# A change to a kernel

A Trainium2 kernel in raw Bass. Each change is traced through the code before it is run; then its result is given, and at the end why.

## The inputs

From the reference program:

~~~python
D_MODEL = 1024
BATCH = 1
SEQ = 1024
DEPTH = 1
DEC_BATCH = 8
DEC_SEQ = 8
PAST_LEN = 1024
PAGE_SIZE = 128
D_CONV = D_MODEL // 2
CONV_WIDTH = 3
N_HEADS = 8
HEAD_DIM = 64
D_ATT = N_HEADS * HEAD_DIM
D_FF = 4 * D_MODEL
Q_BLOCK = 128
RMS_EPS = 1e-6
SB_BIAS_INIT = -8.0
SPLIT_POINTS = (D_CONV, 2 * D_CONV, 3 * D_CONV,
                3 * D_CONV + D_ATT, 3 * D_CONV + 2 * D_ATT, 3 * D_CONV + 3 * D_ATT,
                3 * D_CONV + 3 * D_ATT + D_MODEL)
D_IN = 3 * D_CONV + 3 * D_ATT + 2 * D_MODEL
kernel_name = "hybrid_shortconv_stickbreaking_step"
_drawn_inputs = setup_inputs
def setup_inputs(seed: int = 0) -> dict:
    key = jax.random.key(seed)
    ks = jax.random.split(key, 20)
    n_pages = PAST_LEN // PAGE_SIZE
    n_used = DEC_BATCH * n_pages
    n_pool = n_used + n_used // 4
    f32 = jnp.float32
    x_prompt = jax.random.normal(ks[0], (BATCH, SEQ, D_MODEL), f32)
    x_sample = jax.random.normal(ks[1], (DEC_BATCH, DEC_SEQ, D_MODEL), f32)
    cache_k = jax.random.normal(ks[2], (DEPTH, n_pool, PAGE_SIZE, N_HEADS, HEAD_DIM), f32)
    cache_v = jax.random.normal(ks[3], (DEPTH, n_pool, PAGE_SIZE, N_HEADS, HEAD_DIM), f32)
    state_conv = jax.random.normal(ks[4], (DEPTH, DEC_BATCH, CONV_WIDTH - 1, D_CONV), f32)
    page_table = jax.random.permutation(ks[5], n_pool)[:n_used].astype(jnp.int32).reshape(DEC_BATCH, n_pages)
    norm1_w = 1.0 + 0.02 * jax.random.normal(ks[6], (DEPTH, D_MODEL), f32)
    w_in = jax.random.normal(ks[7], (DEPTH, D_MODEL, D_IN), f32) * D_MODEL ** -0.5
    conv_w = jax.random.normal(ks[8], (DEPTH, CONV_WIDTH, D_CONV), f32) * CONV_WIDTH ** -0.5
    w_proj_conv = jax.random.normal(ks[9], (DEPTH, D_CONV, D_MODEL), f32) * D_CONV ** -0.5
    w_proj_attn = jax.random.normal(ks[10], (DEPTH, D_ATT, D_MODEL), f32) * D_ATT ** -0.5
    att_bias = SB_BIAS_INIT + 0.1 * jax.random.normal(ks[16], (DEPTH, N_HEADS), f32)
    w_out = jax.random.normal(ks[11], (DEPTH, D_MODEL, D_MODEL), f32) * D_MODEL ** -0.5
    norm2_w = 1.0 + 0.02 * jax.random.normal(ks[12], (DEPTH, D_MODEL), f32)
    w_up = jax.random.normal(ks[13], (DEPTH, D_MODEL, D_FF), f32) * D_MODEL ** -0.5
    w_down = jax.random.normal(ks[14], (DEPTH, D_FF, D_MODEL), f32) * D_FF ** -0.5
    norm_f_w = 1.0 + 0.02 * jax.random.normal(ks[15], (D_MODEL,), f32)
    return {"x_prompt": x_prompt, "x_sample": x_sample, "cache_k": cache_k, "cache_v": cache_v,
            "state_conv": state_conv, "page_table": page_table, "norm1_w": norm1_w, "w_in": w_in,
            "conv_w": conv_w, "w_proj_conv": w_proj_conv, "w_proj_attn": w_proj_attn,
            "att_bias": att_bias, "w_out": w_out,
            "norm2_w": norm2_w, "w_up": w_up, "w_down": w_down, "norm_f_w": norm_f_w}
def setup_inputs(seed=0):
    import zlib
    import numpy as np
    out = dict(_drawn_inputs(seed))
    spreads = {}
    factors = {'cache_k': 5.94,
     'cache_v': 4.694,
     'w_proj_attn': 4.687,
     'att_bias': 8.0,
     'norm2_w': 3.39,
     'norm_f_w': 2.846}
    for name, (base, spread) in spreads.items():
        noise = np.random.default_rng([zlib.crc32(name.encode()), seed]).standard_normal(out[name].shape)
        drawn = base * np.exp(spread * noise) if base else spread * noise
        out[name] = __import__('jax').numpy.asarray(drawn.astype(out[name].dtype))
    for name, factor in factors.items():
        out[name] = (out[name] * factor).astype(out[name].dtype)
    return out
~~~

## The kernel

This version passes the check below. Parts that the changes do not touch are left out, as marked.

~~~python
from contextlib import ExitStack
import collections
import concourse.bass as bass
from concourse import mybir
F32 = mybir.dt.float32
F32R = mybir.dt.float32r
I32 = mybir.dt.int32
ALU = mybir.AluOpType
ACT = mybir.ActivationFunctionType
P = 128
EPS = 1e-6
Z_MAX = 40.0
MASKED = -1e30
Q, K, V, C, U, B = range(6)
GRAN = 4
N_CONST = 2
N_COLS_IN = 6
N_EARLY, N_STEPS = 5, 78
CONV_STEPS = 7
def ds(start, size):
    return bass.ds(start, size)
def hybrid_layer(nc, x_prompt, x_sample, cache_k, cache_v, state_conv, page_table, norm1_w, w_in, conv_w,
                 w_proj_conv, w_proj_attn, att_bias, w_out, norm2_w, w_up, w_down, norm_f_w,
                 y_prompt, y_sample, k_prompt, v_prompt, conv_prompt, k_sample, v_sample, conv_sample):
    _, SEQ, D = x_prompt.shape
    NSEQ, NEW, _ = x_sample.shape
    _, N_POOL, PAGE, NH, HD = cache_k.shape
    N_PAGES = page_table.shape[1]
    DC = state_conv.shape[3]
    D_FF = w_up.shape[2]
    SMP = NSEQ * NEW
    NTOK = SEQ + SMP
    KT = D // P
    NB = SEQ // P
    NPAIR = NH * HD // P
    PAST = N_PAGES * PAGE
    KEYS = PAST + SMP
    NQ = D_FF // D
    NITER = NSEQ // 2
    assert PAGE == P and 2 * HD == P and DC == NPAIR * P and NB == 8 and PAST == 8 * P and 2 * NEW * NSEQ == P
    CH = [(0, 364), (364, 728), (728, NTOK)]
    COL = {Q: 3 * DC, K: 3 * DC + D // 2, V: 3 * DC + D, C: DC, U: 2 * DC, B: 0}
    COL_GC, COL_GA = 3 * DC + 3 * NH * HD, 3 * DC + 3 * NH * HD + D
# ... lines 44 to 54 left out
    def rows(w):
        return w.rearrange("o (k p) n -> p (o k) n", p=P)
    win, wpc, wpa, wo, wup, wdn = map(rows, (w_in, w_proj_conv, w_proj_attn, w_out, w_up, w_down))
    ctx = ExitStack()
    with ctx:
        cursor = [(nc.sbuf_base + 31) // 32 * 32]
        def place(name, shape, dt, at=None):
            size = 4
            for n in shape[1:]:
                size *= n
            off = cursor[0] if at is None else at
            if at is None:
                cursor[0] += (size + 31) // 32 * 32
            return nc.alloc_sbuf_tensor_at(name, shape, dt, offset=off)
# ... lines 69 to 75 left out
        N_OLD = 2 * NSEQ
        N_END = 2 + 2 * NSEQ
        AT_CW = NPAIR * N_OLD
        AT_W2 = AT_CW + 3 * NPAIR
        N_COL = AT_W2 + KT
        cols = place("cols", [P, N_COL - AT_CW], F32)
# ... lines 82 to 89 left out
        WIDE = KT * NTOK
# ... lines 91 to 97 left out
        br = place("br", [P, WIDE], F32)
# ... lines 99 to 105 left out
        CW = 364
# ... lines 107 to 109 left out
        CWB = -(-4 * CW // 32) * 32
        XIN = r4 + 4 * NTOK + CWB
# ... lines 112 to 115 left out
        END = max(XIN + 4 * (NB + 1) * P, r4 + 4 * CWB + 4 * NTOK, r4 + 8 * NTOK)
        assert END <= nc.sbuf_usable_end
        gb = [place(f"gb{s}", [P, NTOK], F32, r3 + s * 4 * NTOK) for s in range(KT)]
        gates = nc.dram_tensor("gates", [2 * KT, P, NTOK], F32, kind="Internal").ap()
        NY = 3
# ... lines 121 to 128 left out
        NV = 2 + SEQ + NSEQ * (2 + NEW)
        NZ, NT = 4, 2
        kh = place("kh", [P, NTOK], F32R)
        vcu = place("vcu", [P, NV], F32)
# ... lines 133 to 146 left out
        TILE = 4 * NEW
# ... lines 148 to 159 left out
        def f32(t):
            return t.bitcast(F32)
        def blocks(t, n=P):
            return t.rearrange("p (k n) -> p k n", n=n)
        ps = ctx.enter_context(nc.psum_tensor("ps", [P, 8 * 512], F32))
        X_BANK = [2 + 2 * (b % 3) for b in range(NB + 1)]
        def bank(b, a=0, e=512):
            return ps[:, b * 512 + a:b * 512 + e]
        ZB, TURN, AVB = 3, 5, 7
        SUM = (2, 7)
        credits = []
        def sem(name, credit=0):
            s = ctx.enter_context(nc.semaphore(name))
            if credit:
                credits.append((s, credit))
            return s
# ... lines 176 to 201 left out
        cols_in, cols_turned, cols_made = sem("cols_in"), sem("cols_turned"), sem("cols_made")
        pad_made, conv_step = sem("pad_made"), sem("conv_step")
        ends_made, ends_turned, end_rows_made, ends_out = (sem(n) for n in ("ends_made", "ends_turned", "end_rows_made", "ends_out"))
        page_in = [sem(f"page_in{s}") for s in range(4)]
# ... lines 206 to 230 left out
        f_turned, f_squared, f_root, f_rec, y_made = (sem(n) for n in ("f_turned", "f_squared", "f_root", "f_rec", "y_made"))
        y_out = [sem(f"y_out{s}") for s in range(NY)]
        UNITS = 2 * NB
        UNIT = [(h, t) for top in range(NB - 1, 0, -2) for h in range(2) for t in (top, top - 1)]
        def width(u):
            return (UNIT[u][1] + 1) * P
        def groups(u):
            n = width(u) // P
            return [(a, min(a + GRAN, n)) for a in range(0, n, GRAN)]
        def has(u):
            return 0 <= u < UNITS
        def is_pair_end(u):
            return has(u) and u % 2 == 1
        order = []
        def unit_slot(i, n, fill):
            if has(n + 1):
                order.append(("logits", i, n + 1))
            if has(n):
                order.append(("softplus", i, n))
            if has(n - 1):
                order.append(("suffix", i, n - 1))
            if has(n - 3):
                order.extend(("low", i, n - 3, j) for j in range(len(groups(n - 3))))
            if has(n + 1):
                order.append(("cap", i, n + 1))
            if has(n - 1):
                order.append(("weights", i, n - 1))
            if is_pair_end(n - 4):
                order.append(("out", i, n - 4))
            fill()
            if is_pair_end(n - 3):
                order.extend(("av", i, n - 3, j) for j in range(len(groups(n - 3))))
            if has(n - 2):
                order.extend(("turn", i, n - 2, j) for j in range(len(groups(n - 2))))
        FIRST, LAST = 2, UNITS + 3
        TAIL = UNITS - 1
        N_LATE = 8
        AHEAD = 0.95
        def work(n):
            return 4 * P + sum(width(u) for u in (n + 1, n - 1, n - 2, n - 3) if has(u))
        def nothing():
            pass
        def head_pair(i):
            dense = iter([(k, c) for k in range(6) for c in range(3)])
            late, taps = [], []
            upto = TAIL - 1
            total = sum(work(n) for n in range(FIRST, upto + 1))
            def dense_step():
                order.append(("dense", i, *next(dense)))
            def dense_halves(n):
                if taps:
                    order.append(taps.pop(0))
                seen = sum(work(m) for m in range(FIRST, n + 1))
                while n >= FIRST and len(late) < 2 * N_LATE and seen * 2 * N_LATE >= (len(late) + 1) * total * AHEAD:
                    half = len(late) % 2
                    chunk = next(dense) if half == 0 else late[-1][2:]
                    late.append((("first_half", "second_half")[half], i, *chunk))
                    if late[-1][0] == "first_half" and chunk == (B, 1):
                        order.extend(taps)
                        taps.clear()
                    order.append(late[-1])
                    if late[-1][0] == "first_half" and chunk == (B, 0):
                        taps.extend(("conv", i, w) for w in range(3))
            for n in range(5):
                dense_step()
                if i:
                    unit_slot(i - 1, TAIL + n, nothing)
            dense_step()
            dense_step()
            order.append(("k_out", i, 0))
            unit_slot(i, -1, nothing)
            dense_step()
            order.extend([("k_out", i, 1), ("k_out", i, 2)])
            unit_slot(i, 0, nothing)
            dense_step()
            order.append(("v_out", i, 0))
            unit_slot(i, 1, nothing)
            dense_step()
            order.extend([("v_out", i, 1), ("v_out", i, 2)])
            for n in range(FIRST, upto + 1):
                unit_slot(i, n, lambda: dense_halves(n))
            assert next(dense, None) is None and not taps
        N_GATE = 2 * 3 * 2 * KT
        gate_half = iter([("gate", t, c, half) for t in range(2 * KT) for c in range(3) for half in range(2)])
        def gate_chunk():
            order.append(next(gate_half))
            order.append(next(gate_half))
        for i in range(NPAIR):
            head_pair(i)
        for n in range(TAIL, LAST + 1):
            gate_chunk()
            unit_slot(NPAIR - 1, n, nothing)
        order.append(("p1_end",))
        order.extend(("load", "k", 0, g) for g in range(GRAN))
        BEGIN = 2 * (LAST + 1 - TAIL) + 3
        starts = [BEGIN, BEGIN + 10, BEGIN + 27, BEGIN + 44]
        chain = [starts[1], starts[2], starts[3], starts[3] + 17]
        beside = collections.defaultdict(list)
        for j in range(NITER):
            for t in range(4 * GRAN):
                h = starts[j] + (t // 2 if j == 0 else t)
                beside[h].append(("page", j, t))
# ... lines 333 to 337 left out
        for j in range(NITER):
# ... lines 339 to 341 left out
            at = chain[j]
            beside[at].extend([("s_new", j), ("s_cap", j)])
            beside[at + 1].append(("s_softplus", j))
            beside[at + 2].append(("s_suffix", j))
# ... lines 346 to 358 left out
        for h in range(2 * (LAST + 1 - TAIL), N_GATE):
            order.append(next(gate_half))
            order.extend(beside.pop(h, ()))
        assert not beside
        S_TURNS = [e for e in order if e[0] in ("page", "s_turn_w", "s_new", "s_out")]
        s_no = {e: n for n, e in enumerate(S_TURNS)}
        TURNS = [e for e in order if e[0] in ("k_out", "v_out", "turn")]
        turn_no = {e: n for n, e in enumerate(TURNS)}
        W_TURNS = [e for e in order if e[0] == "turn"]
        w_no = {e: n for n, e in enumerate(W_TURNS)}
        AVS = [e for e in order if e[0] == "av"]
        av_no = {e: n for n, e in enumerate(AVS)}
        assert UNITS % NZ == 0
        def both_turned(u, j):
            return av_no[("av", u[0], u[1] | 1, j)]
        N_DENSE = 18
        P1_DENSE = NPAIR * N_DENSE
        def chunk_read(eng, i, k, c):
            if k in (V, C):
                eng.wait_ge(dense_copied, i * 6 + 3 * (k - V) + c + 1)
            else:
                eng.wait_ge(dense_free, i * 12 + 3 * (k if k < V else k - 2) + c + 1 + 3)
        def bank_free(eng, i, k, c):
            if k == Q:
                eng.wait_ge(dense_free, i * 12 + c + 1)
            else:
                chunk_read(eng, i, k - 1, c)
        def by_dve(t):
            return t % 2 == 1
        def kct_copied(eng, j, t):
            if by_dve(t):
                eng.wait_ge(kct_dve, j * (2 * GRAN) + (t + 1) // 2)
            else:
                eng.wait_ge(kct_act, j * (2 * GRAN) + t // 2 + 1)
        def kct_free(eng, j, t):
            group = j * GRAN + t // GRAN
            if group >= 2:
                eng.wait_ge(logits_done, group - 1)
        def key_use(j):
            return 0 if j == 0 else 2 * j - 1
        def value_use(j):
            return 2 * NITER - 1 if j == NITER - 1 else 2 * j + 2
        def gate_no(e):
            return 3 * e[1] + e[2]
        def apart(eng):
            eng.sem_inc(passed, 1)
        def p1_over(eng):
            eng.wait_ge(o_made, NPAIR * NB)
            eng.wait_ge(dense_free, 12 * NPAIR + 3)
            eng.wait_ge(turned_used, len(AVS))
            for s in range(2):
                eng.wait_ge(stage_out[s], 48 * NPAIR + 1)
        block = ctx.enter_context(nc.Block())
        @block.sync
        def _(sp_):
            def weight_tile(slot, views, wait):
                sp_.wait_ge(w_split, wait)
                apart(sp_)
                dst = blocks(raw[slot])
                for half, view in enumerate(views):
                    sp_.dma_start(dst[:, half * 4:half * 4 + 4, :], view).then_inc(raw_in[slot], 16)
            def halves(w, k0, col):
                return [w[:, k0 + 4 * s:k0 + 4 * s + 4, ds(col, P)] for s in range(2)]
            sp_.dma_start(w1b[:, :], norm1_w.to_broadcast([P, D])).then_inc(w1_in, 16)
            for b in range(0, NB, 2):
                sp_.dma_start(blocks(xr, D)[:, b:b + 2, :], xp[:, b:b + 2, :]).then_inc(x_in[b // 2], 16)
            sp_.dma_start(xr[0:SMP, NB * D:(NB + 1) * D], xs).then_inc(x_in[NB // 2], 16)
            def store_rows(i, tile, j):
                s = (3 * (tile == V) + j) % 2
                sp_.wait_ge(stage_made, i * 6 + 3 * (tile == V) + j + 1)
                apart(sp_)
                prompt, sample = kv_out[tile]
                if j < 2:
                    sp_.dma_start(prompt[:, j * GRAN:(j + 1) * GRAN, ds(i * P, P)], blocks(stage[s])).then_inc(stage_out[s], 16)
                else:
                    sp_.dma_start(sample[:, ds(i * P, P)], stage[s][0:SMP, 0:P]).then_inc(stage_out[s], 16)
            def in_tile(n):
                if n < 6 * NPAIR:
                    i, k = n // 6, n % 6
                    weight_tile(n % 2, halves(win, 0, i * P + COL[k]), n + 1)
                elif n < 6 * NPAIR + 2 * KT:
                    f, k = divmod(n - 6 * NPAIR, 2)
                    weight_tile(n % 2, halves(win, 0, f * P + (COL_GC, COL_GA)[k]), n + 1)
                else:
                    f = n - 6 * NPAIR - 2 * KT
                    weight_tile(n % 2, [wpc[:, 0:4, ds(f * P, P)], wpa[:, 0:4, ds(f * P, P)]], n + 1)
            def page_group(j, g, src, use):
                numbers = [sp_.value_load(pages[0:1, ds(j * (2 * N_PAGES) + g * GRAN + n, 1)]) for n in range(GRAN)]
                for n, page in enumerate(numbers):
                    sp_.dma_start(cache[g][:, n * NPAIR * P:(n + 1) * NPAIR * P].rearrange("p (o n) -> p o n", o=1),
                                  src[ds(page, 1), :, :].rearrange("o p n -> p o n")).then_inc(page_in[g], 16)
            def gate_store(t):
                sp_.wait_ge(gate_free, 3 * t + 3)
                apart(sp_)
                sp_.dma_start(gates[t], gst[t % 2][:, :]).then_inc(gate_out[t % 2], 16)
            in_tile(Q)
            in_tile(K)
            for e in order:
                if e[0] in ("dense", "first_half") and e[3] == 0:
                    in_tile(e[1] * 6 + e[2] + 2)
                elif e[0] == "k_out":
                    store_rows(e[1], K, e[2])
                elif e[0] == "v_out":
                    store_rows(e[1], V, e[2])
                elif e[0] == "gate":
# ... lines 464 to 541 left out
            def step(ins):
                steps[0] += 1
                ins.then_inc(const_step, 1)
                pool.wait_ge(const_step, steps[0])
# ... lines 546 to 553 left out
            def split(t2, s, used):
                pool.wait_ge(raw_in[s], t2 * 32 + 32)
                if used is not None:
                    pool.wait_ge(*used)
                apart(pool)
                g.tensor_copy(wh[s][:, :], raw[s][:, :]).then_inc(w_hi, 1)
                return s
            def split_lo(s, t):
                pool.wait_ge(w_hi, t + 1)
                apart(pool)
                g.tensor_tensor(wl[s][:, :], raw[s][:, :], f32(wh[s][:, :]), ALU.subtract).then_inc(w_split, 1)
# ... lines 565 to 567 left out
            def cap_of(n):
                return ones[:, n * NEW:(n + 1) * NEW]
# ... lines 570 to 591 left out
            def in_tile(n, used):
                split(n // 2, n % 2, used)
                split_lo(n % 2, n)
# ... lines 595 to 609 left out
        def _(pe):
            mm, tr = nc.tensor.matmul, nc.tensor.transpose
            def product(out, w, lo_w, ks, mov_h, mov_l, cols, first=True, last=True):
                n = len(ks)
                for a, k in enumerate(ks):
                    x = slice(k * NTOK + cols[0], k * NTOK + cols[1])
                    for m, (lhs, rhs) in enumerate(((w, mov_h), (w, mov_l), (lo_w, mov_h))):
                        ins = mm(out, lhs[:, k * P:(k + 1) * P], rhs[:, x], start=(first and a == 0 and m == 0),
                                 stop=(last and a == n - 1 and m == 2))
                return ins
            def width_of(c):
                return CH[c][1] - CH[c][0]
# ... lines 622 to 635 left out
            def turn_bank(e):
                n = turn_no[e]
                if n >= 2:
                    was = TURNS[n - 2]
                    if was[0] == "turn":
                        pe.wait_ge(tl_made, w_no[was] + 1)
                    else:
                        pe.wait_ge(stage_made, was[1] * 6 + 3 * (was[0] == "v_out") + was[2] + 1)
                return TURN + n % 2
            def s_turn_bank(e):
# ... lines 646 to 657 left out
            def own_queries(n, p):
                return qblk[:, (n * NPAIR + p) * TILE:(n * NPAIR + p + 1) * TILE]
# ... lines 660 to 834 left out
            base = 6 * NPAIR + 3 * KT + 2
            def plain_tile(slot, tile_no, first_step, mov_h, mov_l, ready=None):
                pe.wait_ge(w_split, tile_no)
                for c in range(3):
                    pe.wait_ge(step_free, first_step + c + 1)
                    if ready is not None:
                        pe.wait_ge(ready[0], ready[1] + c)
                    product(bank(3 * slot + c, 0, width_of(c)), wh[slot], wl[slot], range(KT), mov_h, mov_l, CH[c]).then_inc(step_done, 1)
# ... lines 843 to 845 left out
                def turn_x(g):
                    n = 3 * f + g
                    pe.wait_ge(xt_free, n + 1)
                    for b in range(GRAN * g, min(GRAN * g + GRAN, NB + 1)):
                        m = P if b < NB else SMP
                        ins = tr(bank(6 + n % 2, (b % GRAN) * P, (b % GRAN) * P + m), xin[0:m, b * P:(b + 1) * P], ident[0:m, 0:m])
                    ins.then_inc(xt_turned, 1)
# ... lines 853 to 894 left out
        def _(act):
            A = nc.scalar.activation
# ... lines 897 to 904 left out
            def root(b):
                n, r = (P if b < NB else SMP), stat[b]
                act.wait_ge(x_in[b // 2], 16)
                if b == 0:
                    act.wait_ge(const_step, N_EARLY)
                else:
                    act.wait_ge(x_squared, b)
                A(sq0[0:n, :], xr[0:n, b * D:(b + 1) * D], ACT.Square, accum_out=r[0:n, 0:1]).then_inc(x_squared, 1)
                act.wait_ge(x_squared, b + 1)
                A(r[0:n, 1:2], r[0:n, 0:1], ACT.Sqrt, scale=1.0 / D, bias=eps[0:n, 0:1]).then_inc(x_root, 1)
            root(0)
            root(1)
            act.wait_ge(cols_turned, 1)
            A(ends[:, 0:AT_CW], bank(0, 0, AT_CW), ACT.Copy).then_inc(cols_made, 1)
            A(cols[:, :], bank(0, AT_CW, N_COL), ACT.Copy).then_inc(cols_made, 1)
            for b in range(NB + 1):
                if b + 2 <= NB:
                    root(b + 2)
                n, at = (P if b < NB else SMP), X_BANK[b] * 512
                act.wait_ge(x_turned, b + 1)
                A(blocks(xh, NTOK)[:, :, b * P:b * P + n], blocks(ps[:, at:at + D])[:, :, 0:n], ACT.Copy).then_inc(xh_done, 1)
            act.wait_ge(xl_done, NB + 1)
            act.wait_ge(consts_in, 16 * N_CONST)
            def evac(i, d):
                k, (a, z) = d // 3, CH[d % 3]
                if k == Q:
                    z = min(z, SEQ)
                if k in (Q, K):
                    act.wait_ge(dense_done, i * N_DENSE + d + 1)
                    A((qh, kh)[k][:, a:z], bank(d % 3, 0, z - a), ACT.Copy, scale=HD ** -0.5 if k == Q else 1.0).then_inc(evac_hi, 1)
                elif k == V:
                    if d % 3 == 0:
                        act.wait_ge(dense_free, i * 12 + 3)
                    act.wait_ge(dense_done, i * N_DENSE + d + 1)
                    A(vcu[:, a:z], bank(d % 3, 0, z - a), ACT.Copy).then_inc(dense_copied, 1)
                elif k == C:
                    act.wait_ge(dense_done, i * N_DENSE + d + 1)
                    apart(act)
                    A(br[:, ds(i * NTOK + a, z - a)], bank(d % 3, 0, z - a), ACT.Copy).then_inc(dense_copied, 1)
            def gate_evac(d):
                t, (a, z) = d // 3, CH[d % 3]
                if d % 3 == 0 and t >= 2:
                    act.wait_ge(gate_out[t % 2], 16 * (t // 2))
                act.wait_ge(gate_done, d + 1)
                A(gst[t % 2][:, a:z], bank(d % 2, 0, z - a), ACT.Copy).then_inc(gate_free, 1)
            act.preload_act_table_set("natural_log_exp_and_others")
            for e in order:
                if e[0] in ("dense", "first_half"):
                    d = e[1] * N_DENSE + 3 * e[2] + e[3]
                    if d > 0:
                        evac((d - 1) // N_DENSE, (d - 1) % N_DENSE)
                elif e[0] == "gate":
                    d = gate_no(e)
                    if e[3] == 0:
                        if d == 0:
                            evac(NPAIR - 1, N_DENSE - 1)
                        else:
                            gate_evac(d - 1)
                elif e[0] in ("k_out", "v_out"):
                    i = e[1]
                    m = 3 * (e[0] == "v_out") + e[2]
                    s = m % 2
                    act.wait_ge(turn_full, turn_no[e] + 1)
                    act.wait_ge(stage_out[s], i * 48 + 16 * (m // 2) + 1)
                    if m >= 5:
                        act.wait_ge(v_made, i * 3 + m - 4)
                    n, w = (P, 512) if e[2] < 2 else (SMP, P)
                    tb = (TURN + turn_no[e] % 2) * 512
                    A(stage[s][0:n, 0:w], ps[0:n, tb:tb + w], ACT.Copy).then_inc(stage_made, 1)
                elif e[0] == "softplus":
                    _, i, u = e
                    act.wait_ge(zc_ready, i * UNITS + u + 1)
                    A(sp[u % 2][:, 0:width(u)], zc[u % NZ][:, 0:width(u)], ACT.Exp).then_inc(exp_done, 1)
                    act.wait_ge(exp_done, i * UNITS + u + 1)
                    A(sp[u % 2][:, 0:width(u)], sp[u % 2][:, 0:width(u)], ACT.Ln, bias=1.0).then_inc(sp_made, 1)
                elif e[0] == "weights":
                    _, i, u = e
                    act.wait_ge(arg_made, i * UNITS + u + 1)
                    A(zc[u % NZ][:, 0:width(u)], zc[u % NZ][:, 0:width(u)], ACT.Exp).then_inc(w_made, 1)
                elif e[0] == "turn":
                    _, i, u, j = e
                    a, z = groups(u)[j]
                    n = both_turned((i, u), j)
                    x = UNIT[u][1] % 2 * P
                    act.wait_ge(turn_full, turn_no[e] + 1)
                    if u % 2 == 0 and n >= NT:
                        act.wait_ge(turned_used, n - NT + 1)
                    A(blocks(th[n % NT], 2 * P)[:, 0:z - a, x:x + P], blocks(bank(TURN + turn_no[e] % 2, 0, (z - a) * P)),
                      ACT.Copy).then_inc(th_made, 1)
                elif e[0] == "out":
                    _, i, u = e
# ... lines 996 to 999 left out
                    r, o = slice(h * HD, h * HD + HD), slice(HD - h * HD, 2 * HD - h * HD)
                    A(otmp[r, :], ps[o, AVB * 512:AVB * 512 + 2 * P], ACT.Copy).then_inc(otmp_made, 1)
                elif e[0] == "p1_end":
                    p1_over(act)
                    act.wait_ge(ends_turned, 1)
                    A(end_rows[:, :], ps[0:NPAIR * N_END, 2 * 512:2 * 512 + P], ACT.Copy).then_inc(end_rows_made, 1)
                    act.wait_ge(end_rows_made, 1)
                    for i in range(NPAIR):
# ... lines 1008 to 1010 left out
                elif e[0] == "page":
                    _, j, t = e
                    if not by_dve(t):
                        kct_free(act, j, t)
                        act.wait_ge(s_turned, s_no[e] + 1)
                        A(blocks(kct[t // GRAN % 2][:, :], 512)[:, :, t % GRAN * P:(t % GRAN + 1) * P],
                          blocks(bank(TURN + s_no[e] % 2)), ACT.Copy).then_inc(kct_act, 1)
                elif e[0] == "s_softplus":
                    j = e[1]
# ... lines 1020 to 1027 left out
                elif e[0] == "s_turn_w":
# ... lines 1029 to 1031 left out
                    act.wait_ge(s_turned, s_no[e] + 1)
                    A(swT[0:n, t * 512:t * 512 + w], ps[0:n, tb:tb + w], ACT.Copy).then_inc(swt_made, 1)
                elif e[0] == "s_new_sum":
                    _, j, n = e
                    act.wait_ge(so_full, j * 2 + n + 1)
                    A(so[n][:, :], ps[:, SUM[n] * 512:SUM[n] * 512 + P], ACT.Copy).then_inc(so_copied, 1)
            gate_evac(6 * KT - 1)
            act.wait_ge(so_made, 2 * NITER)
            act.wait_ge(ends_out, 16 * 2 * NPAIR)
            for k in range(KT):
                A(bh[:, k * NTOK:(k + 1) * NTOK], br[:, k * NTOK:(k + 1) * NTOK], ACT.Copy).then_inc(b_hi, 1)
            def sigmoids(f):
                for k in range(2):
                    b = (2 * f + k) % KT
                    act.wait_ge(gate_in[b], 16 * (2 * f // KT + 1))
                    A(gb[b][:, :], gb[b][:, :], ACT.Sigmoid).then_inc(sig_made, 1)
            sigmoids(0)
            for f in range(KT):
                for c in range(3):
# ... lines 1051 to 1053 left out
                    act.wait_ge(m_made, 3 * f + c + 1)
                    A(mh[:, f * NTOK + a:f * NTOK + z], gb[2 * f % KT][:, a:z], ACT.Copy).then_inc(m_hi, 1)
            with act.Fori(0, KT // 2) as j:
                for h in range(2):
                    f = j * 2 + h
                    for g in range(3):
# ... lines 1060 to 1062 left out
                        apart(act)
                        A(x1[:, ds(f * NTOK + g * 512, w)], bank(6 + n % 2, 0, w), ACT.Copy).then_inc(xt_free, 1)
                    for c in range(3):
                        n, (a, z) = 3 * h + c, CH[c]
                        act.wait_ge(step_free, j * 6 + n + 1 + 6)
                        apart(act)
                        A(yh[:, ds(f * NTOK + a, z - a)], x1[:, ds(f * NTOK + a, z - a)], ACT.Copy, scale=w2c[:, ds(f, 1)]).then_inc(y_hi, 1)
                        act.wait_ge(ssq_made, j * 6 + n + 1)
                        apart(act)
                        A(sqt[:, 0:z - a], x1[:, ds(f * NTOK + a, z - a)], ACT.Square).then_inc(sq_made, 1)
            for c in range(3):
                a, z = CH[c]
                act.wait_ge(rms_sum, c + 1)
                if c == 0:
                    act.wait_ge(xt_turned, 3 * KT)
                A(rms[:, a:z], bank(6 + c % 2, 0, z - a), ACT.Sqrt, scale=1.0 / D, bias=eps[:, 0:1]).then_inc(rms_root, 1)
            with act.Fori(0, NQ) as g:
                with act.Fori(0, KT // 2) as j:
                    for n in range(6):
# ... lines 1082 to 1086 left out
                        apart(act)
                        A(hh[:, ds((j * 2 + n // 3) * NTOK + a, z - a)], ts_[s][:, 0:z - a], ACT.Copy).then_inc(h_hi, 1)
            act.preload_act_table_set("sqrt_and_others")
            for b in range(NB + 1):
# ... lines 1091 to 1095 left out
                act.wait_ge(f_squared, b + 1)
                A(r[0:n, 1:2], r[0:n, 0:1], ACT.Sqrt, scale=1.0 / D, bias=eps[0:n, 0:1]).then_inc(f_root, 1)
        @block.vector
        def _(v):
            V_ = nc.vector
            v.wait_ge(const_step, N_EARLY)
            V_.tensor_copy(identr[:, :], ident[:, :]).then_inc(identr_made, 1)
            def scale_rows(b):
                n, r = (P if b < NB else SMP), stat[b]
                v.wait_ge(x_root, b + 1)
                V_.reciprocal(r[0:n, 2:3], r[0:n, 1:2]).then_inc(x_rec, 1)
                v.wait_ge(x_rec, b + 1)
                V_.scalar_tensor_tensor(out=xr[0:n, b * D:(b + 1) * D], in0=xr[0:n, b * D:(b + 1) * D], scalar=r[0:n, 2:3],
                                        in1=w1b[0:n, :], op0=ALU.mult, op1=ALU.mult).then_inc(x_scaled, 1)
            v.wait_ge(w1_in, 16)
            scale_rows(0)
            for b in range(NB + 1):
                if b < NB:
                    scale_rows(b + 1)
                n, at = (P if b < NB else SMP), X_BANK[b] * 512
                v.wait_ge(xh_done, b + 1)
                V_.tensor_tensor(blocks(xl, NTOK)[:, :, b * P:b * P + n], blocks(ps[:, at:at + D])[:, :, 0:n],
                                 f32(blocks(xh, NTOK)[:, :, b * P:b * P + n]), ALU.subtract).then_inc(xl_done, 1)
            v.wait_ge(consts_in, 16 * N_CONST)
            v.wait_ge(cols_made, 2)
            SB = 2 + SEQ
            def evac(i, d):
                k, c = d // 3, d % 3
                a, z = CH[c]
                src = bank(c, 0, z - a)
                if k in (V, C):
                    return
                v.wait_ge(dense_done, i * N_DENSE + d + 1)
                at = i * NTOK
                if k == Q:
                    e = min(z, SEQ)
                    v.wait_ge(evac_hi, i * 6 + d + 1)
                    if c == 2:
                        V_.tensor_scalar(qs[:, ds(i * SMP, SMP)], bank(c, e - a, z - a), HD ** -0.5, None, ALU.mult).then_inc(qs_made, 1)
                    V_.scalar_tensor_tensor(out=ql[:, a:e], in0=bank(c, 0, e - a), scalar=HD ** -0.5, in1=f32(qh[:, a:e]),
                                            op0=ALU.mult, op1=ALU.subtract).then_inc(dense_free, 1)
                elif k == K:
                    v.wait_ge(evac_hi, i * 6 + d + 1)
                    if c == 2:
                        V_.tensor_copy(ks[:, ds(i * SMP, SMP)], bank(c, SEQ - a, z - a)).then_inc(ks_made, 1)
                    V_.tensor_tensor(kl[:, a:z], src, f32(kh[:, a:z]), ALU.subtract).then_inc(dense_free, 1)
                elif k == U:
                    if c == 0:
                        v.wait_ge(turn_full, turn_no[("v_out", i, 2)] + 1)
                        V_.memset(vcu[:, 0:2], 0.0).then_inc(pad_made, 1)
                        V_.tensor_copy(vcu[:, SB:NV].rearrange("p (b x) -> p b x", x=2 + NEW)[:, :, 0:2],
                                       ends[:, ds(i * N_OLD, N_OLD)].rearrange("p (b w) -> p b w", w=2)).then_inc(pad_made, 1)
                    e = min(z, SEQ)
                    chunk_read(v, i, C, c)
                    ins = V_.tensor_tensor(vcu[:, 2 + a:2 + e], ps[:, c * 512:c * 512 + e - a], br[:, ds(at + a, e - a)], ALU.mult)
                    if c == 2:
                        ins.then_inc(conv_step, 1)
                        x = c * 512 + e - a
                        ins = V_.tensor_tensor(vcu[:, SB:NV].rearrange("p (b x) -> p b x", x=2 + NEW)[:, :, 2:2 + NEW],
                                               ps[:, x:x + SMP].rearrange("p (b t) -> p b t", t=NEW),
                                               br[:, ds(at + SEQ, SMP)].rearrange("p (b t) -> p b t", t=NEW), ALU.mult)
                    ins.then_inc(dense_free, 1)
                elif k == B:
                    if c == 0:
                        v.wait_ge(conv_step, i * CONV_STEPS + CONV_STEPS)
                    V_.tensor_tensor(br[:, ds(at + a, z - a)], src, br[:, ds(at + a, z - a)], ALU.mult).then_inc(dense_free, 1)
            def conv(i, w):
                if w == 0:
                    chunk_read(v, i, U, 2)
                    v.wait_ge(pad_made, i * 2 + 2)
                    v.wait_ge(conv_step, i * CONV_STEPS + 1)
                    V_.tensor_copy(ends[:, ds(i * 2 + AT_CW, 2)], vcu[:, SEQ:SEQ + 2]).then_inc(ends_made, 1)
                    V_.tensor_copy(ends[:, ds(i * N_OLD, N_OLD)].rearrange("p (b w) -> p b w", w=2),
                                   vcu[:, SB:NV].rearrange("p (b x) -> p b x", x=2 + NEW)[:, :, NEW:NEW + 2]).then_inc(ends_made, 1)
                wc = cols[:, ds(i + w * NPAIR, 1)]
                outs = (br[:, ds(i * NTOK, SEQ)], br[:, ds(i * NTOK + SEQ, SMP)].rearrange("p (b t) -> p b t", t=NEW))
                ins_ = (vcu[:, w:w + SEQ], vcu[:, SB:NV].rearrange("p (b x) -> p b x", x=2 + NEW)[:, :, w:w + NEW])
                for q in range(2):
                    if w == 0:
                        op = V_.tensor_scalar(outs[q], ins_[q], wc, None, ALU.mult)
                    else:
                        v.wait_ge(conv_step, i * CONV_STEPS + 1 + 2 * (w - 1) + q + 1)
                        op = V_.scalar_tensor_tensor(out=outs[q], in0=ins_[q], scalar=wc, in1=outs[q], op0=ALU.mult, op1=ALU.add)
                    op.then_inc(conv_step, 1)
            def own_q(j):
                for n in range(2):
                    for h in range(2):
                        r = slice(h * HD, h * HD + HD)
                        own = n * 2 * NEW + h * NEW
                        dst = qblk[r, n * NPAIR * TILE:(n + 1) * NPAIR * TILE].rearrange("p (w x) -> p w x", x=TILE)[:, :, own:own + NEW]
                        src = qs[r, :].rearrange("p (w x) -> p w x", x=SMP)[:, :, ds(j * (2 * NEW) + n * NEW, NEW)]
                        V_.tensor_copy(dst, src).then_inc(qblk_made, 1)
            for e in order:
                i = e[1] if len(e) > 1 else 0
                if e[0] in ("dense", "first_half"):
                    d = i * N_DENSE + 3 * e[2] + e[3]
                    if d > 0:
                        evac((d - 1) // N_DENSE, (d - 1) % N_DENSE)
                elif e[0] == "gate":
                    if gate_no(e) == 0 and e[3] == 0:
                        evac(NPAIR - 1, N_DENSE - 1)
                elif e[0] == "conv":
                    conv(i, e[2])
                elif e[0] == "cap":
                    u = e[2]
                    W, h = width(u), UNIT[u][0]
                    v.wait_ge(z_full, i * UNITS + u + 1)
                    bias = bias_p[:, ds(i * 2 + h, 1)]
                    if W > P:
                        V_.tensor_scalar(zc[u % NZ][:, 0:W - P], ps[:, ZB * 512:ZB * 512 + W - P], bias, Z_MAX, ALU.add, ALU.min)
                    V_.scalar_tensor_tensor(out=zc[u % NZ][:, W - P:W], in0=ps[:, ZB * 512 + W - P:ZB * 512 + W], scalar=bias,
                                            in1=diag_cap[:, :], op0=ALU.add, op1=ALU.min).then_inc(zc_ready, 1)
                elif e[0] == "suffix":
                    u = e[2]
                    W = width(u)
                    rev = sp[u % 2][:, 0:W][:, ::-1]
                    v.wait_ge(sp_made, i * UNITS + u + 1)
                    V_.tensor_tensor_scan(rev, rev, rev, 0.0, ALU.add, ALU.bypass).then_inc(suffix_made, 1)
                    v.wait_ge(suffix_made, i * UNITS + u + 1)
                    V_.tensor_tensor(zc[u % NZ][:, 0:W], zc[u % NZ][:, 0:W], sp[u % 2][:, 0:W], ALU.subtract).then_inc(arg_made, 1)
                elif e[0] == "low":
# ... lines 1217 to 1222 left out
                    V_.tensor_tensor(blocks(tl[s], 2 * P)[:, 0:z - a, x:x + P], blocks(bank(TURN + turn_no[turn] % 2, 0, (z - a) * P)),
                                     f32(blocks(th[s], 2 * P)[:, 0:z - a, x:x + P]), ALU.subtract).then_inc(tl_made, 1)
                elif e[0] == "v_out":
                    m = 3 + e[2]
                    s = m % 2
# ... lines 1228 to 1238 left out
                elif e[0] == "out":
# ... lines 1240 to 1242 left out
                    v.wait_ge(otmp_made, i * NB + u // 2 + 1)
                    V_.tensor_tensor(br[r, ds(i * NTOK + (4 * NTOK + t // 2 * (2 * P)), 2 * P)], ps[r, AVB * 512:AVB * 512 + 2 * P],
                                     otmp[r, :], ALU.add).then_inc(o_made, 1)
                elif e[0] == "p1_end":
                    p1_over(v)
# ... lines 1248 to 1260 left out
                elif e[0] == "s_cap":
# ... lines 1262 to 1264 left out
                    V_.scalar_tensor_tensor(out=zs_c[:, PAST:KEYS], in0=bank(TURN + s_no[new] % 2, 0, SMP), scalar=bias_s[:, 0:1],
                                            in1=new_cap[:, ds(j * SMP, SMP)], op0=ALU.add, op1=ALU.min).then_inc(new_z_read, 1)
                    V_.tensor_scalar(zs_c[:, 0:PAST], ps[:, ZB * 512:ZB * 512 + PAST], bias_s[:, 0:1], Z_MAX,
                                     ALU.add, ALU.min).then_inc(s_zc, 1)
                    if j + 1 < NITER:
                        own_q(j + 1)
                elif e[0] == "s_suffix":
                    j = e[1]
                    rev = sp_s[:, :][:, ::-1]
                    v.wait_ge(s_sp, j + 1)
                    V_.tensor_tensor_scan(rev, rev, rev, 0.0, ALU.add, ALU.bypass).then_inc(s_suffix, 1)
                    v.wait_ge(s_suffix, j + 1)
                    V_.tensor_tensor(zs_c[:, :], zs_c[:, :], sp_s[:, :], ALU.subtract).then_inc(s_arg, 1)
# ... lines 1278 to 1287 left out
            for k in range(KT):
                x = slice(k * NTOK, (k + 1) * NTOK)
                v.wait_ge(b_hi, k + 1)
                V_.tensor_tensor(bl[:, x], br[:, x], f32(bh[:, x]), ALU.subtract).then_inc(b_lo, 1)
            def m_low(d):
                f, (a, z) = d // 3, CH[d % 3]
                v.wait_ge(m_hi, d + 1)
                V_.tensor_tensor(ml[:, f * NTOK + a:f * NTOK + z], gb[2 * f % KT][:, a:z], f32(mh[:, f * NTOK + a:f * NTOK + z]),
                                 ALU.subtract).then_inc(m_lo, 1)
            for d in range(3 * KT):
# ... lines 1298 to 1300 left out
                v.wait_ge(proj_done, d + 1)
                V_.tensor_tensor(gc, bank(2 + 2 * (d % 2), 0, z - a), gc, ALU.mult).then_inc(gated_c, 1)
                V_.tensor_tensor(ga, bank(3 + 2 * (d % 2), 0, z - a), ga, ALU.mult).then_inc(gated_a, 1)
                if d:
                    m_low(d - 1)
                v.wait_ge(gated_c, d + 1)
                v.wait_ge(gated_a, d + 1)
                V_.tensor_tensor(gc, gc, ga, ALU.add).then_inc(m_made, 1)
            m_low(3 * KT - 1)
            V_.memset(ssq[:, :], 0.0).then_inc(ssq_made, 1)
            with v.Fori(0, KT // 2) as j:
                for h in range(2):
                    f = j * 2 + h
                    for c in range(3):
# ... lines 1315 to 1318 left out
                        v.wait_ge(step_done, j * 6 + n + 1)
                        V_.tensor_tensor(x, bank(n, 0, z - a), x, ALU.add).then_inc(step_free, 1)
                        v.wait_ge(step_free, j * 6 + n + 1 + 6)
                        v.wait_ge(y_hi, j * 6 + n + 1)
                        V_.scalar_tensor_tensor(out=yl[:, y], in0=x, scalar=w2c[:, ds(f, 1)], in1=f32(yh[:, y]),
                                                op0=ALU.mult, op1=ALU.subtract).then_inc(y_lo, 1)
                        v.wait_ge(sq_made, j * 6 + n + 1)
                        v.wait_ge(ssq_made, j * 6 + n + 1)
                        V_.tensor_tensor(ssq[:, a:z], ssq[:, a:z], sqt[:, 0:z - a], ALU.add).then_inc(ssq_made, 1)
            for c in range(3):
                a, z = CH[c]
# ... lines 1330 to 1332 left out
            with v.Fori(0, NQ) as g:
                with v.Fori(0, KT // 2) as j:
                    def low(n):
                        a, z = CH[n % 3]
                        y = ds((j * 2 + n // 3) * NTOK + a, z - a)
                        v.wait_ge(h_hi, g * (3 * KT) + j * 6 + n + 1)
                        V_.tensor_tensor(hl[:, y], ts_[n % 2][:, 0:z - a], f32(hh[:, y]), ALU.subtract).then_inc(h_lo, 1)
                    for n in range(6):
                        a, z = CH[n % 3]
                        v.wait_ge(step_done, g * (6 * KT) + j * 6 + 3 * KT + n + 1)
                        V_.scalar_tensor_tensor(out=tt[n % 2][:, 0:z - a], in0=bank(n, 0, z - a), scalar=0.0, in1=rms[:, a:z],
                                                op0=ALU.max, op1=ALU.mult).then_inc(step_free, 1)
                        if n >= 1:
                            low(n - 1)
                    low(5)
                with v.Fori(0, KT // 2) as j:
                    for n in range(6):
                        a, z = CH[n % 3]
                        x = x1[:, ds((j * 2 + n // 3) * NTOK + a, z - a)]
                        v.wait_ge(step_done, g * (6 * KT) + j * 6 + 6 * KT + n + 1)
                        V_.tensor_tensor(x, bank(n, 0, z - a), x, ALU.add).then_inc(step_free, 1)
            v.wait_ge(wf_in, 16)
            for b in range(NB + 1):
# ... lines 1356 to 1361 left out
                V_.scalar_tensor_tensor(out=yst[s][0:n, :], in0=ps[0:n, (b % 4) * 1024:(b % 4) * 1024 + D], scalar=r[0:n, 2:3],
                                        in1=wfb[0:n, :], op0=ALU.mult, op1=ALU.mult).then_inc(y_made, 1)
INPUTS = ["x_prompt", "x_sample", "cache_k", "cache_v", "state_conv", "page_table", "norm1_w", "w_in", "conv_w",
          "w_proj_conv", "w_proj_attn", "att_bias", "w_out", "norm2_w", "w_up", "w_down", "norm_f_w"]
def kernel(**inputs):
# ... lines 1367 to 1377 left out
    for name in INPUTS:
        a = np.ascontiguousarray(inputs[name])
        arrays["in_" + name] = a
        args.append(nc.dram_tensor("in_" + name, a.shape, mybir.dt.from_np(a.dtype), kind="ExternalInput").ap())
    for name, shape in shapes:
        args.append(nc.dram_tensor("out_" + name, shape, F32, kind="ExternalOutput").ap())
# ... lines 1384 to 1387 left out
~~~

## The check

Each version is built for the chip and then run in the instruction-level simulator with its race detector on. The run must end, and the outputs must be finite and agree with the reference within bounds. A version can fail by a data race, a semaphore race, a deadlock, NaN or inf, wrong values, a read of memory that it has not written, or a refusal by the build. The simulator fills memory that was never written with NaN and refuses most reads of bytes that still belong to an earlier tile.

## Change 1, to the kernel above

~~~diff
--- before.py
+++ after.py
@@ -249,10 +249,10 @@
                 order.append(("softplus", i, n))
             if has(n - 1):
                 order.append(("suffix", i, n - 1))
+            if has(n + 1):
+                order.append(("cap", i, n + 1))
             if has(n - 3):
                 order.extend(("low", i, n - 3, j) for j in range(len(groups(n - 3))))
-            if has(n + 1):
-                order.append(("cap", i, n + 1))
             if has(n - 1):
                 order.append(("weights", i, n - 1))
             if is_pair_end(n - 4):
@@ -291,6 +291,10 @@
                     order.append(late[-1])
                     if late[-1][0] == "first_half" and chunk == (B, 0):
                         taps.extend(("conv", i, w) for w in range(3))
+            def late_work(n):
+                dense_halves(n)
+                if n == FIRST:
+                    order.append(("v_out", i, 2))
             for n in range(5):
                 dense_step()
                 if i:
@@ -303,12 +307,12 @@
             order.extend([("k_out", i, 1), ("k_out", i, 2)])
             unit_slot(i, 0, nothing)
             dense_step()
+            unit_slot(i, 1, nothing)
             order.append(("v_out", i, 0))
-            unit_slot(i, 1, nothing)
             dense_step()
-            order.extend([("v_out", i, 1), ("v_out", i, 2)])
+            order.append(("v_out", i, 1))
             for n in range(FIRST, upto + 1):
-                unit_slot(i, n, lambda: dense_halves(n))
+                unit_slot(i, n, lambda: late_work(n))
             assert next(dense, None) is None and not taps
         N_GATE = 2 * 3 * 2 * KT
         gate_half = iter([("gate", t, c, half) for t in range(2 * KT) for c in range(3) for half in range(2)])
@@ -402,6 +406,11 @@
             return 3 * e[1] + e[2]
         def apart(eng):
             eng.sem_inc(passed, 1)
+        SB = 2 + SEQ
+        def taps(i, w):
+            return (cols[:, ds(i + w * NPAIR, 1)],
+                    (br[:, ds(i * NTOK, SEQ)], br[:, ds(i * NTOK + SEQ, SMP)].rearrange("p (b t) -> p b t", t=NEW)),
+                    (vcu[:, w:w + SEQ], vcu[:, SB:NV].rearrange("p (b x) -> p b x", x=2 + NEW)[:, :, w:w + NEW]))
         def p1_over(eng):
             eng.wait_ge(o_made, NPAIR * NB)
             eng.wait_ge(dense_free, 12 * NPAIR + 3)
@@ -971,6 +980,13 @@
                     n, w = (P, 512) if e[2] < 2 else (SMP, P)
                     tb = (TURN + turn_no[e] % 2) * 512
                     A(stage[s][0:n, 0:w], ps[0:n, tb:tb + w], ACT.Copy).then_inc(stage_made, 1)
+                elif e[0] == "conv" and e[2] == 0:
+                    i = e[1]
+                    wc, outs, ins_ = taps(i, 0)
+                    chunk_read(act, i, U, 2)
+                    act.wait_ge(pad_made, i * 2 + 2)
+                    for q in range(2):
+                        A(outs[q], ins_[q], ACT.Copy, scale=wc).then_inc(conv_step, 1)
                 elif e[0] == "softplus":
                     _, i, u = e
                     act.wait_ge(zc_ready, i * UNITS + u + 1)
@@ -1118,7 +1134,6 @@
                                  f32(blocks(xh, NTOK)[:, :, b * P:b * P + n]), ALU.subtract).then_inc(xl_done, 1)
             v.wait_ge(consts_in, 16 * N_CONST)
             v.wait_ge(cols_made, 2)
-            SB = 2 + SEQ
             def evac(i, d):
                 k, c = d // 3, d % 3
                 a, z = CH[c]
@@ -1167,16 +1182,12 @@
                     V_.tensor_copy(ends[:, ds(i * 2 + AT_CW, 2)], vcu[:, SEQ:SEQ + 2]).then_inc(ends_made, 1)
                     V_.tensor_copy(ends[:, ds(i * N_OLD, N_OLD)].rearrange("p (b w) -> p b w", w=2),
                                    vcu[:, SB:NV].rearrange("p (b x) -> p b x", x=2 + NEW)[:, :, NEW:NEW + 2]).then_inc(ends_made, 1)
-                wc = cols[:, ds(i + w * NPAIR, 1)]
-                outs = (br[:, ds(i * NTOK, SEQ)], br[:, ds(i * NTOK + SEQ, SMP)].rearrange("p (b t) -> p b t", t=NEW))
-                ins_ = (vcu[:, w:w + SEQ], vcu[:, SB:NV].rearrange("p (b x) -> p b x", x=2 + NEW)[:, :, w:w + NEW])
-                for q in range(2):
-                    if w == 0:
-                        op = V_.tensor_scalar(outs[q], ins_[q], wc, None, ALU.mult)
-                    else:
+                else:
+                    wc, outs, ins_ = taps(i, w)
+                    for q in range(2):
                         v.wait_ge(conv_step, i * CONV_STEPS + 1 + 2 * (w - 1) + q + 1)
-                        op = V_.scalar_tensor_tensor(out=outs[q], in0=ins_[q], scalar=wc, in1=outs[q], op0=ALU.mult, op1=ALU.add)
-                    op.then_inc(conv_step, 1)
+                        V_.scalar_tensor_tensor(out=outs[q], in0=ins_[q], scalar=wc, in1=outs[q], op0=ALU.mult,
+                                                op1=ALU.add).then_inc(conv_step, 1)
             def own_q(j):
                 for n in range(2):
                     for h in range(2):
@@ -1187,7 +1198,7 @@
                         V_.tensor_copy(dst, src).then_inc(qblk_made, 1)
             for e in order:
                 i = e[1] if len(e) > 1 else 0
-                if e[0] in ("dense", "first_half"):
+                if e[0] in ("dense", "second_half"):
                     d = i * N_DENSE + 3 * e[2] + e[3]
                     if d > 0:
                         evac((d - 1) // N_DENSE, (d - 1) % N_DENSE)
~~~

### Trace

1. The diff, hunk by hunk.
 - `unit_slot`: `("cap", i, n + 1)` moves ahead of `("low", i, n - 3, j)`. Touches zc slots, PSUM banks at `ZB`, the TURN banks, `zc_ready`, `tl_made`.
 - New `late_work(n)`: calls `dense_halves(n)`, and at `n == FIRST` appends `("v_out", i, 2)`.
 - `("v_out", i, 0)` goes after slot 1; `("v_out", i, 2)` leaves its old place; the fill becomes `late_work`. Touches `vcu`, `stage`, the TURN banks.
 - `SB` and a function `taps(i, w)` become shared by the engine blocks.
 - ACT gains the conv step for w = 0: reads `vcu` and `cols`, writes `br`, increments `conv_step`.
 - DVE `conv` keeps only the `ends` copies for w = 0 and uses `taps` for w = 1, 2.
 - DVE runs `evac` at `("dense", "second_half")` in place of `("dense", "first_half")`.

2. Cap before low. With u = n+1, cap writes `zc[(n+1) % 4]`, the slot of unit n-3. Does any reader of unit n-3 remain? Its last reader is PE's turn, emitted at the end of slot n-1 (`("turn", i, n - 2, j)` there). Formerly `low` of n-3 stood between. Now cap waits only `v.wait_ge(z_full, i * UNITS + u + 1)`. PE issues logits n+1 at the start of slot n, after that turn, and the Trainium skill (TensorE page) states that matmuls start and complete in program order, so `z_full` covers the turn. The WAR is ordered by that.

3. Can cap-first make PE and DVE wait on each other? PE's turns in slot n-1 wait `tl_made` for the turn two back. A unit has at most two groups (8 blocks / GRAN 4), so two back lies at the latest in unit n-4, whose lows stand in slot n-1, before the cap of slot n. No cycle arises.

4. v_out move. `head_pair` uses ten dense steps first: Q0..2, K0, K1, then K2, V0, then V1, then V2, then C0. `("v_out", i, 0)` needs `vcu` columns 0 to 512, that is V0 and V1; ACT evacuates V1 at the V2 dense event, before slot 1. `("v_out", i, 1)` follows C0, where ACT evacuates V2. `("v_out", i, 2)` lands in slot 2's fill, before the turn of unit 0 at that slot's end, so the six row turns keep their sequence and `turn_no` is derived from `order`. The memset of `vcu` for U waits `turn_full` of that event, and U evacuations come later (step 5). The left-out v_out lines on DVE are not judged.

5. Late halves, in units of P columns. The widths of units 0 to 15 are 8,7,8,7,6,5,6,5,4,3,4,3,2,1,2,1. `work(n)` for n = 2..14: 26, 33, 31, 31, 27, 25, 23, 23, 19, 17, 15, 15, 11; total 296, times `AHEAD` 281.2. The loop adds a half while seen * 16 >= (len + 1) * 281.2, so the halves after slot n are floor(seen * 16 / 281.2):
 - n = 2: seen 26, 1 half.
 - n = 3: 59, 3. n = 4: 90, 5. n = 5: 121, 6. n = 6: 148, 8. n = 7: 173, 9.
 - n = 8: seen 196, 3136 against 11 * 281.2 = 3093.2 and 12 * 281.2 = 3374.4, so 11.
 - n = 9: 219, 3504 against 3374.4 and 3655.6, so 12.
 - n = 10: 238, 13.
 The halves in sequence are C1f, C1s, C2f, C2s, U0f, U0s, U1f, U1s, U2f, U2s, B0f (11th), B0s (12th), B1f (13th). So B0f is the last half in slot 8 and B0s is in slot 9.

6. Conv placement. After B0f, `taps.extend(("conv", i, w) for w in range(3))`. (Inside `head_pair` the local list `taps` shadows the new function, harmlessly.) In slot 9, `dense_halves` first runs `order.append(taps.pop(0))`, then the loop appends B0s. The order is: B0f, ..., conv 0, B0s, ..., conv 1, conv 2, B1f.

7. DVE evacuations under the new test. U2 is d = 14, evacuated when the event has d = 15, which is B0. Formerly that was B0f in slot 8, before conv 0. Now it is `"second_half"` of B0, which by step 6 comes after conv 0 in DVE's own program.

8. Does conv 0 on DVE need U2? Its first line, unchanged, is `chunk_read(v, i, U, 2)`. With k = 4 this is `eng.wait_ge(dense_free, i * 12 + 3 * (4 - 2) + 2 + 1 + 3)`, so 12 for i = 0. The printed increments of `dense_free` are all DVE's `evac`: Q three, K three, U three, B three per head pair. The +3 matches a starting credit of three: Q at i = 0 waits 1 to 3 in `bank_free`, and the end total is `12 * NPAIR + 3`. Before conv 0 of i = 0 DVE has evacuated Q (3), K (3), U0 at U1s and U1 at U2s: 3 + 3 + 3 + 2 = 11. Value 12 comes only from the U2 evacuation.

9. That evacuation stands after the wait in the same DVE instruction stream, so DVE stops at 11 < 12 for ever. A second wait there, `v.wait_ge(conv_step, i * CONV_STEPS + 1)`, also depends on U2's first product. ACT's conv 0 runs `chunk_read(act, i, U, 2)` on the same value and stops too. PE needs `zc_ready` and `tl_made` from DVE and stops behind them. It happens at i = 0, on every schedule.

10. Remaining places. Dense banks: B0f in bank 0 needs U0's evacuation, at U1s in slot 6 or later, which precedes it. B0 itself at B1s would follow conv 2, and B2 falls to the next head pair's first dense event or the first gate. The ACT op is an activation Copy with a [P, 1] fp32 `cols` operand as scale, SBUF to SBUF; `act.wait_ge(pad_made, i * 2 + 2)` covers the pad and, since DVE passed `v.wait_ge(cols_made, 2)` before it raised `pad_made`, also ACT's own write of `cols` at the start. `conv_step` now has two engines incrementing; ACT's pair starts only after `dense_free` 12i+12, raised by DVE's instruction after the first `conv_step` increment. The ACT conv, the B evacuations and the `conv_step` increments are not reached.

11. Weighing. The zc reuse of step 2 is ordered by PE. The DVE wait for U2's evacuation ahead of that evacuation is certain in the first head pair, at slot 9, before the ACT conv could run. The forecast is a hang: DVE waits for `dense_free` 12 while holding the only instruction that raises it.

Verdict before the run: it deadlocks (chance of passing: 3 in 100).

### Result

The version deadlocked.

~~~text
DeadlockException: Deadlock detected!
simulate(): machine quiescent with 29 timeline(s) still parked — deadlock:
  core 0 I-11369: parked on SemWait { wait: SyncWait { sync_type: semaphore, id: 123, ant_name: Some("dense_free"), wait_mode: sem_ge_imm, wait_value: Some(12), wait_reg: None }, receive_overhead_ns: 11 }
  core 0 I-1925: parked on SemWait { wait: SyncWait { sync_type: semaphore, id: 122, ant_name: Some("dense_done"), wait_mode: sem_ge_reg, wait_value: None, wait_reg: Some("Pool_tmp_1909") }, receive_overhead_ns: 8 }
  core 0 I-206: parked on SemWait { wait: SyncWait { sync_type: semaphore, id: 108, ant_name: Some("w_split"), wait_mode: sem_ge_imm, wait_value: Some(10), wait_reg: None }, receive_overhead_ns: 0 }
  core 0 I-2921: parked on SemWait { wait: SyncWait { sync_type: semaphore, id: 129, ant_name: Some("tl_made"), wait_mode: sem_ge_imm, wait_value: Some(15), wait_reg: None }, receive_overhead_ns: 29 }
  core 0 I-9670: parked on SemWait { w
~~~

## Trying a fix

Steps 6 to 9 found it: `dense_free` 12 in the message is `chunk_read(..., U, 2)` at conv 0, ahead of B0s. The taps must follow B0s. The shared `conv_step` also lets DVE's tap 1, q = 0, stand in for ACT's second increment, so tap 1 must wait for both.

~~~diff
--- before.py
+++ after.py
@@ -290,5 +290,5 @@
                         taps.clear()
                     order.append(late[-1])
-                    if late[-1][0] == "first_half" and chunk == (B, 0):
+                    if late[-1][0] == "second_half" and chunk == (B, 0):
                         taps.extend(("conv", i, w) for w in range(3))
             def late_work(n):
@@ -1186,5 +1186,5 @@
                     wc, outs, ins_ = taps(i, w)
                     for q in range(2):
-                        v.wait_ge(conv_step, i * CONV_STEPS + 1 + 2 * (w - 1) + q + 1)
+                        v.wait_ge(conv_step, i * CONV_STEPS + 1 + 2 * (w - 1) + (q if w > 1 else 1) + 1)
                         V_.scalar_tensor_tensor(out=outs[q], in0=ins_[q], scalar=wc, in1=outs[q], op0=ALU.mult,
                                                 op1=ALU.add).then_inc(conv_step, 1)
~~~

B0s now evacuates U2 in slot 9. Slot 10 places conv 0, then flushes conv 1 and 2 before B1f, so B0's evacuation at B1s finds seven `conv_step` increments per pair. Tap 1 waits for 7i+3, both ACT writes, before DVE adds its own increment. The remaining risk is the moved `v_out` and the early cap, whose partner lines on PE and DVE are partly left out; the printed orders look sound. Chance of passing: 83 in 100.

The patched version passed the check.

The run confirms the cure; the patched version was not run on a chip. The try says `conv_step` "also lets" tap 1 stand in for ACT's second increment. In the change's own order, slot 10's low, which reads `th` written by ACT after conv 0, stands between; its wait for that write is among the left-out lines and is inferred from the read. The first hunk put conv 0 and conv 1 together, so the second is needed there, though untested alone. Tap 1's first half gives up overlap with ACT's second.

## Why change 1 failed

The rule is the code's own: a stream cannot pass a wait that only its later instruction satisfies. Before the change DVE evacuated U2 at the first half of (B, 0), and the taps are queued after that half; this protected `chunk_read(v, i, U, 2)`. A chip would hang too (not run).

The patch's wait follows a second rule: where two engines raise one semaphore, a count proves a particular write only if no unordered increment can fill it.

The trace in hindsight. The forecast was right. Steps 7 to 9 decided it. The recount agrees: work total 296, halves 11 after slot 8 and 12 after slot 9.

Step 8 inferred the credit of three, since the line that creates `dense_free` is left out; the parked value of 12 fits it. Step 2 rested on left-out PE lines for which instruction last reads the zc slot, and step 4 left the hidden DVE v_out lines open. The failing result did not settle these. The patched version keeps the cap order and the v_out move and passed, so on the simulator neither of them fails.

To carry over. When a change moves an engine's evacuation from one schedule event to a later one, find each wait in that same engine's stream on the moved increment and check that it still comes after it, counting the semaphore at that point. A wait in another engine's stream matters in the same way where the moved evacuation in turn waits for that engine.
